# A change to a kernel

A Trainium2 kernel in raw Bass. Each change is traced through the code before it is run; then its result is given, and at the end why.

## The inputs

From the reference program:

~~~python
D_MODEL = 1024
BATCH = 1
SEQ = 128
DEPTH = 2
DEC_BATCH = 1
DEC_SEQ = 512
PAST_LEN = 128
GRID_W = 64
WIN_H = 8
WIN_W = 16
H_A = 8
HD_A = 64
A_WIDTH = H_A * HD_A
H_B = 4
HD_B = 128
B_WIDTH = H_B * HD_B
D_FF = 2816
N_MOD = 9
CHUNK = 128
Q_BLOCK = 128
ROPE_THETA = 10000.0
EPS = 1e-6
IN_COLS = 3 * A_WIDTH + 4 * B_WIDTH + 4 * H_B + 2 * D_MODEL
kernel_name = "hybrid_natten_mlstm_diffusion_step"
_drawn_inputs = setup_inputs
def setup_inputs(seed: int = 0) -> dict:
    key = jax.random.key(seed)
    ks = jax.random.split(key, 32)
    nrm = lambda k, shape, s=1.0: jax.random.normal(k, shape, jnp.float32) * s
    b_gates = jnp.concatenate([
        nrm(ks[24], (DEPTH, H_B), 0.1),
        3.0 + nrm(ks[25], (DEPTH, H_B), 0.5),
        nrm(ks[26], (DEPTH, H_B), 0.1),
        3.0 + nrm(ks[27], (DEPTH, H_B), 0.5)], axis=-1)
    return {
        "x_prompt": nrm(ks[0], (BATCH, SEQ, D_MODEL)),
        "x_sample": nrm(ks[1], (DEC_BATCH, DEC_SEQ, D_MODEL)),
        "cache_k": nrm(ks[2], (DEC_BATCH, DEPTH, PAST_LEN, H_A, HD_A)),
        "cache_v": nrm(ks[3], (DEC_BATCH, DEPTH, PAST_LEN, H_A, HD_A)),
        "state_C": nrm(ks[4], (DEC_BATCH, DEPTH, 2, H_B, HD_B, HD_B), 0.1),
        "state_n": nrm(ks[5], (DEC_BATCH, DEPTH, 2, H_B, HD_B), 0.3),
        "state_m": nrm(ks[6], (DEC_BATCH, DEPTH, 2, H_B), 0.5),
        "c": nrm(ks[7], (DEC_BATCH, D_MODEL)),
        "c_ctx": nrm(ks[8], (D_MODEL,)),
        "w_ada": nrm(ks[9], (DEPTH, D_MODEL, N_MOD * D_MODEL), D_MODEL ** -0.5),
        "b_ada": nrm(ks[10], (DEPTH, N_MOD * D_MODEL), 0.02),
        "g_norm": 1.0 + nrm(ks[11], (DEPTH, 3, D_MODEL), 0.05),
        "w_up1": nrm(ks[12], (DEPTH, D_MODEL, 2 * D_FF), D_MODEL ** -0.5),
        "w_dn1": nrm(ks[13], (DEPTH, D_FF, D_MODEL), D_FF ** -0.5),
        "w_in": nrm(ks[14], (DEPTH, D_MODEL, IN_COLS), D_MODEL ** -0.5),
        "b_gates": b_gates,
        "g_qn": 1.0 + nrm(ks[15], (DEPTH, HD_A), 0.05),
        "g_kn": 1.0 + nrm(ks[16], (DEPTH, HD_A), 0.05),
        "rpb": nrm(ks[17], (DEPTH, H_A, 2 * WIN_H - 1, 2 * WIN_W - 1), 0.1),
        "g_hn": 1.0 + nrm(ks[18], (DEPTH, B_WIDTH), 0.05),
        "w_pa": nrm(ks[19], (DEPTH, A_WIDTH, D_MODEL), A_WIDTH ** -0.5),
        "w_pb": nrm(ks[20], (DEPTH, B_WIDTH, D_MODEL), B_WIDTH ** -0.5),
        "w_o": nrm(ks[21], (DEPTH, D_MODEL, D_MODEL), D_MODEL ** -0.5),
        "w_up2": nrm(ks[22], (DEPTH, D_MODEL, 2 * D_FF), D_MODEL ** -0.5),
        "w_dn2": nrm(ks[23], (DEPTH, D_FF, D_MODEL), D_FF ** -0.5),
    }
def setup_inputs(seed=0):
    import zlib
    import numpy as np
    out = dict(_drawn_inputs(seed))
    spreads = {}
    factors = {'state_C': 4.77, 'state_n': 4.484, 'state_m': 8.0, 'g_qn': 8.0, 'rpb': 8.0, 'g_hn': 4.675}
    for name, (base, spread) in spreads.items():
        noise = np.random.default_rng([zlib.crc32(name.encode()), seed]).standard_normal(out[name].shape)
        drawn = base * np.exp(spread * noise) if base else spread * noise
        out[name] = __import__('jax').numpy.asarray(drawn.astype(out[name].dtype))
    for name, factor in factors.items():
        out[name] = (out[name] * factor).astype(out[name].dtype)
    return out
~~~

## The kernel

This version passes the check below. Parts that the changes do not touch are left out, as marked.

~~~python
from contextlib import ExitStack
import concourse.bass as bass
from concourse import mybir
F32 = mybir.dt.float32
F32R = mybir.dt.float32r
ACT = mybir.ActivationFunctionType
ALU = mybir.AluOpType
AX_X = mybir.AxisListType.X
P = 128
D_MODEL = 1024
KT = D_MODEL // P
DEPTH = 2
GRID_W = 64
NLAT = 512
NCTX = 128
NTOK = NLAT + NCTX
ROWS = NLAT // GRID_W
H_A, HD_A = 8, 64
H_B, HD_B = 4, 128
# ... lines 20 to 22 left out
T1 = 384
T2 = NTOK - T1
R1 = T1 // GRID_W
CH = NTOK // P
LCH = NLAT // P
FF_PARTS = (8, 8, 6)
assert sum(FF_PARTS) * P == D_FF
VW = HD_B + 1
ROWP = 36
# ... lines 32 to 36 left out
C_ID, C_SEL, C_ON, C_ROT, C_MASK, C_RESET = 0, 128, 256, 384, 512, 768
# ... lines 38 to 42 left out
ROW_STEPS, ROW_ABS, ROW_M = 18, 1, 8
NUM_FWD, NUM_BWD = 9, 10
NUM_STEPS = H_B * (NUM_FWD + NUM_BWD)
JOBS = N_MOD // 3
JOB_W = 3 * D_MODEL
# ... lines 48 to 55 stand in the diff
X_UPD = 2 * 3 * KT + KT
X_IN = 16
H_TILES = 4 * KT
def build(nc, io):
# ... lines 60 to 75 stand in the diff
        cond = sb("cond", [P, KT, 2])
        job_par = sb("job_par", [P, JOBS * DEPTH * (JOB_T + KT)])
        mod = sb("mod", [P, N_MOD * KT, 2])
# ... lines 79 to 83 left out
        def area(at, *shape):
            n = 1
            for s in shape:
                n *= s
            a = pool[:, at:at + n]
            if len(shape) == 2:
                return a.rearrange("p (a b) -> p a b", b=shape[1])
            if len(shape) == 3:
                return a.rearrange("p (a b c) -> p a b c", b=shape[1], c=shape[2])
            return a
# ... lines 94 to 97 left out
        qkv = area(0, 12, NTOK)
# ... lines 99 to 105 left out
        wt, st, hnum = area(5120, NTOK), area(5760, NTOK), area(6400, CH, VW)
        c_out = area(7045, 2, VW)
        v_aug = area(7680, CH, H_B, VW)
# ... lines 109 to 111 left out
        num, kw = area(15380, CH, VW), area(16025, CH, P)
        col = area(16665, 4, CH * ROWP)
        row_gate, row_m_rel = area(17408, NTOK), area(18048, NTOK)
        row_exp, row_lf, row_b, row_m = (area(12820 + i * NTOK, NTOK) for i in range(4))
        row_g, row_a, row_w = area(15380, NTOK), area(16020, NTOK), area(18688, NTOK)
# ... lines 117 to 123 stand in the diff
        head_sel = const[:, C_SEL:C_SEL + P].rearrange("p (t r) -> p t r", r=16)
        mean_ones = const[:, C_ON:C_ON + P]
        rot = const[:, C_ROT:C_ROT + P]
        mask = const[:, C_MASK:C_MASK + 2 * P].rearrange("p (a b) -> p a b", b=P)
        reset = const[:, C_RESET:C_RESET + NTOK]
        mprev, dec = small[:, 0:8], small[:, 8:48].rearrange("p (a b) -> p a b", b=CH)
        hss, den = small[:, 48:68], small[:, 68:73]
        gcols = col.rearrange("p k (c r) -> p k c r", r=ROWP)
        bank = [ctx.enter_context(nc.psum_tensor(f"pair{b}", [P, 3, 512], F32)) for b in range(2)]
# ... lines 133 to 138 stand in the diff
            return bank[b][:, 2, :].rearrange("p (a b) -> p a b", b=T2)
        def by_column(ap):
            return ap.rearrange("p (c r) -> p r c", r=ROWS)
# ... lines 142 to 149 left out
        lo_ready = [sem("lo_ready0"), sem("lo_ready1")]
        strip_done = [sem("strip_done0"), sem("strip_done1")]
        taken = [sem("taken0"), sem("taken1")]
# ... lines 153 to 160 left out
        h_scaled, h_hi_ready, h_lo_ready = (sem(s) for s in ("h_scaled", "h_hi_ready", "h_lo_ready"))
# ... lines 162 to 175 left out
        row_step, row_act = sem("row_step"), sem("row_act")
        cols_done, cols_ready = sem("cols_done"), sem("cols_ready")
        c_in = [sem("c_in0"), sem("c_in1")]
        kq_done, mb_done, mb_taken, wt_ready, st_ready, kw_ready, upd_done = (sem(s) for s in (
            "kq_done", "mb_done", "mb_taken", "wt_ready", "st_ready", "kw_ready", "upd_done"))
        intra_done, inter_done, c_step, num_step = sem("intra_done"), sem("inter_done"), sem("c_step"), sem("num_step")
# ... lines 182 to 195 stand in the diff
        def filled(l, pair):
            return l * PAIRS + pair + 2
        def ada_steps(l, j):
# ... lines 199 to 213 left out
        def settle(eng):
            eng.sem_inc(settled, 1)
        block = ctx.enter_context(nc.Block())
        @block.sync
        def _(sp):
            for s in range(2):
                sp.sem_inc(raw_free[s], 1)
            def load(s, l, use, src):
                sp.wait_ge(raw_free[s], l * SPLITS[s] + use + 1)
                sp.dma_start(w_raw[:, s, 0:src.shape[-1]], src).then_inc(landed[s], 16)
# ... lines 224 to 256 left out
            with sp.Fori(0, DEPTH) as l:
# ... lines 258 to 263 left out
                sp.wait_ge(mods, l * (3 * JOBS) + 9)
                for h in range(H_A):
                    if h >= 2:
                        sp.wait_ge(s_taken, l * NUNIT + (h - 1) * CH)
                    sp.dma_start(bias[:, 3 * (h % 2):3 * (h % 2) + 3, :],
                                 io["bias"][bass.ds(l, 1), h].rearrange("a p k n -> p (a k) n")
                                 ).then_inc(bias_in[h % 2], 16)
                with sp.Fori(1, INB_PAIRS) as i:
# ... lines 272 to 285 stand in the diff
                ffn(l, (F2 + 1, F2), io["up2"], io["dn2a"], io["dn2b"], (2,))
            sp.wait_ge(x_upd, X_IN + DEPTH * X_UPD)
            sp.dma_start(io["y"], x[:]).then_inc(out_done, 16)
            sp.wait_ge(out_done, 16)
            sp.wait_ge(kv_out, DEPTH * 32)
            sp.wait_ge(cout_out, DEPTH * 8 * 16)
            sp.wait_ge(m_out, DEPTH * 32)
        @block.gpsimd
        def _(po):
            def split_lo(s, l, n):
                po.wait_ge(hi_ready[s], l * SPLITS[s] + n + 1)
                nc.gpsimd.tensor_tensor(w_lo[:, s, :], w_raw[:, s, :], w_hi[:, s, :].bitcast(F32),
                                        ALU.subtract).then_inc(lo_ready[s], 1)
                po.wait_ge(lo_ready[s], l * SPLITS[s] + n + 1)
                po.sem_inc(raw_free[s], 1)
            with po.Fori(0, DEPTH) as l:
# ... lines 302 to 311 left out
                po.dma_start(io["new_v"][bass.ds(l, 1)].rearrange("a p f t -> p (a f) t"),
                             qkv[:, 8:12, NLAT:NTOK]).then_inc(kv_out, 16)
                for s in range(2):
                    split_lo(s, l, INB + 1 - s)
                po.wait_ge(at_done, (l + 1) * CH)
                settle(po)
                po.dma_start(pool[:, 10260:10260 + NTOK + NLAT], io["rope"]).then_inc(rope_in, 16)
                with po.Fori(1, INB_PAIRS) as i:
# ... lines 320 to 350 stand in the diff
        @block.scalar
        def _(ac):
            ac.dma_start(const[:], io["const"]).then_inc(const_in, 16)
            ac.dma_start(cond[:], io["cond"]).then_inc(const_in, 16)
            ac.dma_start(job_par[:], io["job_par"]).then_inc(const_in, 16)
            ac.dma_start(x[:], io["x"]).then_inc(x_upd, X_IN)
            for s in range(2):
                ac.sem_inc(strip_done[s], 1)
# ... lines 359 to 361 left out
            def split_hi(s, l, n):
                ac.wait_ge(strip_done[s], l * SPLITS[s] + n + 1)
                ac.wait_ge(landed[s], (l * SPLITS[s] + n) * 16 + 16)
                nc.scalar.activation(w_hi[:, s, :], w_raw[:, s, :], ACT.Copy).then_inc(hi_ready[s], 1)
# ... lines 366 to 429 left out
            with ac.Fori(0, DEPTH) as l:
# ... lines 431 to 489 left out
                nc.scalar.activation(col[:, 1, :], m1[:, 180:360], ACT.Exp).then_inc(cols_ready, 1)
                nc.scalar.activation(small[:, 8:48], m1[:, 360:400], ACT.Exp).then_inc(cols_ready, 1)
                nc.scalar.activation(col[:, 2, :], m2[:, 0:180], ACT.Exp).then_inc(cols_ready, 1)
                nc.scalar.activation(col[:, 3, :], m2[:, 180:360], ACT.Exp, scale=-1.0).then_inc(cols_ready, 1)
                ac.wait_ge(cols_ready, l * 5 + 5)
                for n in range(2 * H_B):
                    h, back = n // 2, n % 2
                    ac.wait_ge(mb_taken, (l * 8 + n + 1) * 2)
# ... lines 498 to 507 stand in the diff
                    ac.wait_ge(strip_done[1], filled(l, OB + p))
                    nc.scalar.activation(ob_sig[:, 2 * p:2 * p + 2, 0:T1], piece1(p), ACT.Sigmoid).then_inc(ob_done, 1)
                    nc.scalar.activation(ob_sig[:, 2 * p:2 * p + 2, T1:NTOK], piece2(p), ACT.Sigmoid)\
                        .then_inc(taken[p], 1)
                    ac.wait_ge(taken[p], fills(l, OB + p) + 1)
                    for t in range(2 * p, 2 * p + 2):
                        nc.scalar.activation(ob_sig[:, t, :], ob_sig[:, t, :], ACT.Copy,
# ... lines 515 to 534 stand in the diff
        @block.tensor
        def _(pe):
            def passes(s, k, t, out1, out2, xh, xl, begin, end, shared=False):
                w = slice(k * P, (k + 1) * P)
                for j, (a, b) in enumerate(((w_hi, xh), (w_hi, xl), (w_lo, xh))):
                    first, last = begin and j == 0, end and j == 2
                    nc.tensor.matmul(out1, a[:, s, w], b[:, t, 0:T1], start=first, stop=last)
                    mm = nc.tensor.matmul(out2, a[:, s, w], b[:, t, T1:NTOK], start=first and not (shared and s == 1),
                                          stop=last and not (shared and s == 0))
                return mm
            def strip(s, l, n, out1, out2, xh, xl, tiles):
                pe.wait_ge(lo_ready[s], l * SPLITS[s] + n + 1)
                for k, t in enumerate(tiles):
                    mm = passes(s, k, t, out1, out2, xh, xl, k == 0, k == len(tiles) - 1)
                mm.then_inc(strip_done[s], 1)
            def pair(l, at, pos, xh, xl, tiles, ready=None, extra=0, q=0, tiles1=None):
                b = at % 2
                pe.wait_ge(taken[b], q + fills(l, at))
                out = [(bank[b][:, s, 0:T1], bank[b][:, 2, s * T2:(s + 1) * T2]) for s in range(2)]
                before = [q * 2 + (at + (extra if s == 0 else 0)) for s in range(2)]
                if ready is None:
                    for s in range(2):
                        strip(s, l, before[s], *out[s], xh, xl, tiles1 if s and tiles1 else tiles)
                    return
                for s in range(2):
                    pe.wait_ge(lo_ready[s], l * SPLITS[s] + before[s] + 1)
                for k in tiles:
                    pe.wait_ge(h_lo_ready, ready + (k + 1))
                    for s in range(2):
                        mm = passes(s, k, k, *out[s], xh, xl, k == 0, k == len(tiles) - 1, True)
                        if k == len(tiles) - 1:
                            mm.then_inc(strip_done[s], 1)
# ... lines 567 to 612 left out
            with pe.Fori(0, DEPTH) as l:
# ... lines 614 to 679 left out
                def weighted(u):
# ... lines 681 to 688 left out
                    for j in js:
                        mm = nc.tensor.matmul(pb[:, 1 + u % 2, 0:HD_A], p_t[:, u % 2, j * P:(j + 1) * P], values[j],
# ... lines 691 to 700 left out
                for c in range(CH):
                    if c >= 2:
                        pe.wait_ge(at_lo, l * CH + c - 1)
                    for f in range(4):
                        mm = nc.tensor.transpose(pa[:, c % 2, f * P:(f + 1) * P], att[:, c, f * P:(f + 1) * P], ident)
# ... lines 706 to 713 stand in the diff
                    nc.tensor.matmul(pa[:, t % 2, :], rot, qkv[:, t, 0:NLAT], start=True, stop=True)\
                        .then_inc(rot_done, 1)
                pe.wait_ge(rope_step, l * 24 + 24)
                for c in range(CH):
                    if c >= 2:
                        pe.wait_ge(kt_taken, l * CH + c - 1)
                    for h in range(H_B):
                        mm = nc.tensor.transpose((pa[:, 2, :], pb[:, 0, :])[c % 2][:, h * P:(h + 1) * P],
                                                 qkv[:, 4 + h, c * P:(c + 1) * P], ident)
                    mm.then_inc(kt_done, 1)
                for c in range(CH):
                    if c >= 2:
                        pe.wait_ge(va_taken, l * CH + c - 1)
                    for h in range(H_B):
                        mm = nc.tensor.transpose((pb[:, 1, :], pb[:, 2, :])[c % 2][:, h * P:(h + 1) * P],
# ... lines 729 to 732 left out
                rows = slice(0, ROWP)
                for out, pairs_ in ((m1, (row_g, row_a)), (m2, (row_w, row_m))):
                    for j, r in enumerate(pairs_):
                        for c in range(CH):
                            at = (j * CH + c) * ROWP
                            mm = nc.tensor.transpose(out[:, at:at + ROWP], r[rows, c * P:(c + 1) * P],
                                                     ident[rows, 0:ROWP])
                    if out is m1:
                        for n in range(2 * H_B):
                            e = P - 1 if n % 2 == 0 else 0
                            pick = ident[rows, row_of(n):row_of(n) + 1].broadcast_to([ROWP, P])
                            ends = row_a[rows, :].rearrange("p (c t) -> p c t", t=P)[:, :, e]
                            mm = nc.tensor.matmul(m1[:, 360 + n * CH:360 + (n + 1) * CH], pick, ends, start=True, stop=True)
                    mm.then_inc(cols_done, 1)
                pe.wait_ge(kt_taken, l * CH + CH)
# ... lines 748 to 753 stand in the diff
                    rest = 1 if n % 2 == 0 else 0
                    if n >= 1:
                        pe.wait_ge(num_step, steps_before(l, n - 1) + 5)
                        pe.wait_ge(cout_ready, g)
                    if n % 2 == 0:
                        for c in range(CH):
                            cc = slice(c * P, (c + 1) * P)
                            out = pa[:, 0, cc] if c < LCH else pa[:, 1, 0:P]
                            mm = nc.tensor.matmul(out, qkv[:, 4 + h, cc], qkv[:, h, cc], start=True, stop=True)
# ... lines 763 to 791 stand in the diff
                    pair(l, OB + p, p, h_hi, h_lo, range(KT), None, 1)
                pe.wait_ge(hb_step, l * 3 + 3)
                for c in range(CH):
                    if c >= 2:
                        pe.wait_ge(ht_prod, l * CH + c - 1)
# ... lines 797 to 806 stand in the diff
        @block.vector
        def _(dv):
            dv.sem_inc(g_lo_ready, 2)
            dv.sem_inc(ty_step, 1)
# ... lines 811 to 940 left out
            with dv.Fori(0, DEPTH) as l:
# ... lines 942 to 1006 left out
                with dv.Fori(0, INB_PAIRS // 2) as q:
                    for b in range(2):
                        dv.wait_ge(strip_done[1], q * 2 + filled(l, INB + b))
                        nc.vector.tensor_copy(qkv[:, bass.ds(q * 4 + 2 * b, 2), 0:T1], piece1(b))
                        nc.vector.tensor_copy(qkv[:, bass.ds(q * 4 + 2 * b, 2), T1:NTOK], piece2(b)).then_inc(taken[b], 1)
                dv.wait_ge(rope_in, l * 16 + 16)
                for t in range(8):
                    r, sc = l * 24 + 3 * t, 1.0 if t < 4 else HD_B ** -0.5
                    dv.wait_ge(rot_done, l * 8 + t + 1)
                    if t >= 2:
                        dv.wait_ge(rope_step, r - 3)
# ... lines 1018 to 1025 stand in the diff
                    nc.vector.tensor_tensor(qkv[:, t, 0:NLAT], qkv[:, t, 0:NLAT], rtmp[:, t % 2, :], ALU.add)\
                        .then_inc(rope_step, 1)
                dv.wait_ge(rope_step, l * 24 + 24)
                at = [l * ROW_STEPS]
                def step(ins):
                    ins.then_inc(row_step, 1)
                    at[0] = at[0] + 1
                    dv.wait_ge(row_step, at[0])
# ... lines 1034 to 1064 left out
                step(v.tensor_tensor(chunks(row_w[r0, :]), chunks(row_g[r0, :]),
                                     chunks(row_m_rel[r0, :])[:, :, P - 1:P].broadcast_to([ROWP, CH, P]), ALU.subtract))
                step(v.tensor_tensor(chunks(row_w[rb, :]), chunks(row_g[rb, :]),
# ... lines 1068 to 1084 stand in the diff
                                    gcols[:, 2, :, r:r + 1].broadcast_to([P, CH, P]), ALU.mult).then_inc(kw_ready, 1)
                    dv.wait_ge(upd_done, g + 1)
                    dv.wait_ge(c_in[n % 2], (l * 4 + n // 2) * 16 + 16)
                    for j in range(3):
                        if j >= 1:
                            dv.wait_ge(c_step, g * 3 + j)
                        v.scalar_tensor_tensor(c_seq[n % 2][:, j + 1, :], c_seq[n % 2][:, j, :], dec[:, n, order[j]:order[j] + 1],
                                               m1[:, j * VW:(j + 1) * VW], ALU.mult, ALU.add).then_inc(c_step, 1)
# ... lines 1093 to 1096 left out
                    v.tensor_tensor(st[:, 0:NLAT], wt[:, 0:NLAT], pa[:, 0, :], ALU.mult).then_inc(st_ready, 1)
                    v.tensor_tensor(st[:, NLAT:NTOK], wt[:, NLAT:NTOK], pa[:, 1, 0:P], ALU.mult).then_inc(st_ready, 1)
                    s0 = steps_before(l, n)
                    dv.wait_ge(intra_done, g + 1)
                    dv.wait_ge(inter_done, g + 1)
# ... lines 1102 to 1121 stand in the diff
                    dv.wait_ge(num_step, s0 + 6)
                    v.tensor_tensor(den, den, num[:, :, HD_B], ALU.max).then_inc(num_step, 1)
                    dv.wait_ge(num_step, s0 + 7)
                    v.reciprocal(den, den).then_inc(num_step, 1)
                    dv.wait_ge(num_step, s0 + 8)
                    out = hb[:, :, h * P:(h + 1) * P] if back == 0 else hnum[:, :, 0:HD_B]
                    if n == 0:
                        dv.wait_ge(m_out, l * 32 + 32)
                    v.tensor_tensor(out, num[:, :, 0:HD_B], den[:, :, None].broadcast_to([P, CH, HD_B]), ALU.mult)\
                        .then_inc(num_step, 1)
                    if back:
# ... lines 1133 to 1138 stand in the diff
                v.tensor_reduce(hss, pool[:, 10260:12820].rearrange("p (a b) -> p a b", b=P), AX_X, ALU.add)\
                    .then_inc(hb_step, 1)
                dv.wait_ge(hb_act, l * 2 + 2)
                hb20 = pool[:, 12820:15380].rearrange("p (a b) -> p a b", b=P)
                v.tensor_tensor(hb20, hb20, hss[:, :, None].broadcast_to([P, CH * H_B, P]), ALU.mult).then_inc(hb_step, 1)
# ... lines 1144 to 1151 stand in the diff
                    if c >= 2:
                        dv.wait_ge(ht_lo, l * CH + c - 1)
                    v.tensor_tensor(hbt[:, c % 2, :].rearrange("p (f t) -> p f t", f=4),
                                    (m1, m2)[c % 2][:, 0:512].rearrange("p (f t) -> p f t", f=4),
                                    ob_sig[:, :, c * P:(c + 1) * P], ALU.mult).then_inc(ht_prod, 1)
# ... lines 1157 to 1175 stand in the diff
def kernel(x_prompt, x_sample, cache_k, cache_v, state_C, state_n, state_m, c, c_ctx,
           w_ada, b_ada, g_norm, w_up1, w_dn1, w_in, b_gates, g_qn, g_kn, rpb, g_hn,
           w_pa, w_pb, w_o, w_up2, w_dn2):
# ... lines 1179 to 1183 left out
    def strips(w):
        w = A(w)
        l, k, n = w.shape
        return w.reshape(l, k // P, P, n // P, P).transpose(0, 3, 2, 1, 4).reshape(l, n // P, P, k)
# ... lines 1188 to 1190 left out
    def interleave(a, b):
        return np.stack([a, b], axis=2).reshape(a.shape[0], -1, *a.shape[2:])
# ... lines 1193 to 1195 left out
    def down(w):
        w, out, r = A(w), [], 0
        for n in FF_PARTS:
            out.append(strips(w[:, r:r + n * P]))
            r += n * P
        return np.concatenate(out[:2], axis=1), out[2]
# ... lines 1202 to 1208 stand in the diff
        wg[:, :, to:to + H_B] = win[:, :, aw + bw + j * H_B:aw + bw + (j + 1) * H_B]
    par = np.zeros((DEPTH, P, N_PAR), f32)
    par[:, :, P_GQK] = np.tile(A(g_qn), (1, 2))
    par[:, :, P_GQK + 1] = np.tile(A(g_kn), (1, 2))
    par[:, :, P_GHN:P_BG] = columns(g_hn, H_B)
    for to, j in gate_at:
# ... lines 1215 to 1226 left out
    pick = (np.arange(16)[:, None] == np.arange(1024)[None] // HD_A).astype(f32)
    const[:, C_ON:C_ON + P] = 1.0 / D_MODEL
    half = HD_B // 2
# ... lines 1230 to 1262 left out
    arrays = {
        "x": xs.T.reshape(KT, P, NTOK).transpose(1, 0, 2),
        "cond": np.stack([A(c)[0].reshape(KT, P).T, A(c_ctx).reshape(KT, P).T], axis=2),
        "const": const, "pick": pick, "rope": rope, "par": par, "bias": bias,
        "cache_k": A(cache_k)[0].reshape(DEPTH, P, 4, P).transpose(0, 3, 2, 1),
# ... lines 1268 to 1274 stand in the diff
            "new_c": (DEPTH, P, 2 * H_B, VW), "new_m": (DEPTH, 2, H_B, 1)}
    nc = bacc.Bacc("TRN2", target_bir_lowering=False, num_devices=1)
    io, feed = {}, {}
    for name, a in arrays.items():
        a = np.ascontiguousarray(a)
        feed[f"in_{name}"] = a
        io[name] = nc.dram_tensor(f"in_{name}", a.shape, F32, kind="ExternalInput").ap()
    for name, shape in outs.items():
        io[name] = nc.dram_tensor(f"out_{name}", shape, F32, kind="ExternalOutput").ap()
# ... lines 1284 to 1293 left out
~~~

## The check

Each version is built for the chip and then run in the instruction-level simulator with its race detector on. The run must end, and the outputs must be finite and agree with the reference within bounds. A version can fail by a data race, a semaphore race, a deadlock, NaN or inf, wrong values, a read of memory that it has not written, or a refusal by the build. The simulator fills memory that was never written with NaN and refuses most reads of bytes that still belong to an earlier tile.

## Change 1, to the kernel above

~~~diff
--- before.py
+++ after.py
@@ -48,8 +48,8 @@
 JOB_PARTS = JOB_W // 1024
 JOB_T = JOB_W // P
 FFN_PAIRS = D_FF // P + 3 * KT // 2
-INA_PAIRS, INB_PAIRS, OB_PAIRS, Y_PAIRS, O_PAIRS = 6, 6, 2, 2 * KT, KT // 2
-MIX_PAIRS = INA_PAIRS + INB_PAIRS + OB_PAIRS + Y_PAIRS + O_PAIRS
+INA_PAIRS, INB_PAIRS, YA_PAIRS, OB_PAIRS, YB_PAIRS, O_PAIRS = 6, 6, KT, 2, KT, KT // 2
+MIX_PAIRS = INA_PAIRS + INB_PAIRS + YA_PAIRS + OB_PAIRS + YB_PAIRS + O_PAIRS
 PAIRS = 2 * FFN_PAIRS + MIX_PAIRS
 SPLITS = (PAIRS + 1, PAIRS)
 BUF = PAIRS // 2
@@ -60,16 +60,22 @@
     with ExitStack() as ctx:
         def sb(name, shape, dt=F32):
             return ctx.enter_context(nc.sbuf_tensor(name, shape, dt))
+        def shared(name, shape):
+            with nc.sbuf_tensor(name + "32", shape, F32) as scratch:
+                pass
+            return sb(name, shape, F32R), scratch
         def sem(name):
             return ctx.enter_context(nc.semaphore(name))
         x = sb("x", [P, KT, NTOK])
         h_hi = sb("h_hi", [P, KT, NTOK], F32R)
         h_lo = sb("h_lo", [P, KT, NTOK], F32R)
-        g_hi = sb("g_hi", [P, 8, NTOK], F32R)
-        g_lo = sb("g_lo", [P, 8, NTOK], F32R)
+        g_hi, g_hi32 = shared("g_hi", [P, 8, NTOK])
+        g_lo, g_lo32 = shared("g_lo", [P, 8, NTOK])
         w_raw = sb("w_raw", [P, 2, 1024])
         w_hi = sb("w_hi", [P, 2, 1024], F32R)
         w_lo = sb("w_lo", [P, 2, 1024], F32R)
+        with nc.sbuf_tensor("b_hi", [P, H_B, NTOK], F32R) as b_hi, nc.sbuf_tensor("b_lo", [P, H_B, NTOK], F32R) as b_lo:
+            pass
         pool = sb("pool", [P, 19328])
         const = sb("const", [P, N_CONST])
         par = sb("par", [P, N_PAR])
@@ -117,7 +123,7 @@
         rtmp = area(12820, 2, NLAT)
         c_seq = [area(17408, LCH, VW), area(18688, LCH, VW)]
         hsq = area(10260, CH, 512)
-        ob_sig, y = area(0, H_B, NTOK), area(2560, KT, NTOK)
+        ob_sig = area(5120, H_B, NTOK)
         br_sig, ty = area(7680, 2, NTOK), area(8960, 2, NTOK)
         hbt = area(10260, 2, 512)
         ident, one = const[:, C_ID:C_ID + P], const[:, C_ONE:C_ONE + 1]
@@ -133,6 +139,8 @@
         m1 = ctx.enter_context(nc.psum_tensor("m1", [P, 512], F32))
         m2 = ctx.enter_context(nc.psum_tensor("m2", [P, 512], F32))
         pa, pb = bank
+        def y(d):
+            return (g_hi32 if d < 4 else g_lo32)[:, 4 + d % 4, :]
         def piece1(b):
             return bank[b][:, 0:2, 0:T1]
         def piece2(b):
@@ -182,14 +190,15 @@
         cout_ready, cout_out, m_out = sem("cout_ready"), sem("cout_out"), sem("m_out")
         hb_step, hb_act = sem("hb_step"), sem("hb_act")
         ht_done, ht_prod, ht_hi, ht_lo = (sem(s) for s in ("ht_done", "ht_prod", "ht_hi", "ht_lo"))
-        ob_done, br_done, ty_step = sem("ob_done"), sem("br_done"), sem("ty_step")
+        ob_done, ga_done, br_done, ty_step = sem("ob_done"), sem("ga_done"), sem("br_done"), sem("ty_step")
         out_done = sem("out_done")
         F1 = 0
         INA = FFN_PAIRS
         INB = INA + INA_PAIRS
-        OB = INB + INB_PAIRS
-        YS = OB + OB_PAIRS
-        OS = YS + Y_PAIRS
+        YA = INB + INB_PAIRS
+        OB = YA + YA_PAIRS
+        YB = OB + OB_PAIRS
+        OS = YB + YB_PAIRS
         F2 = OS + O_PAIRS
         def fills(l, pair):
             return l * BUF + pair // 2 + 1
@@ -272,14 +281,13 @@
                     for s in range(2):
                         load(s, l, INB + 1 - s + i,
                              io["w_in"][l, bass.ds(i * 2 + 12 + s, 1), :, :].rearrange("a p n -> p (a n)"))
+                def gated(first, gate_strips, out_strips):
+                    with sp.Fori(0, KT) as d:
+                        load(0, l, d + (first + 1), io["w_in"][l, bass.ds(d + gate_strips, 1), :, :].rearrange("a p n -> p (a n)"))
+                        load(1, l, d + first, io["w_pab"][l, bass.ds(d + out_strips, 1), :, :].rearrange("a p n -> p (a n)"))
+                gated(YA, 28, 0)
                 stream(l, OB_PAIRS, (OB + 1, OB), io["w_in"][:, 24:28])
-                with sp.Fori(0, KT) as d:
-                    for s in range(2):
-                        load(s, l, d * 2 + (YS + 1 - s),
-                             io["w_in"][l, bass.ds(d * 2 + 28 + s, 1), :, :].rearrange("a p n -> p (a n)"))
-                    for s in range(2):
-                        load(s, l, d * 2 + (YS + 2 - s),
-                             io["w_pab"][l, bass.ds(d * 2 + s, 1), :, :].rearrange("a p n -> p (a n)"))
+                gated(YB, 28 + KT, KT)
                 stream(l, O_PAIRS, (OS + 1, OS), io["w_o"])
                 sp.wait_ge(ht_lo, (l + 1) * CH)
                 settle(sp)
@@ -320,31 +328,35 @@
                     for s in range(2):
                         split_lo(s, l, i + INB + 1 - s)
                 for s in range(2):
-                    split_lo(s, l, OB + 1 - s)
+                    split_lo(s, l, YA + 1 - s)
                 po.wait_ge(row_step, l * ROW_STEPS + ROW_M)
                 settle(po)
                 po.dma_start(io["new_m"][bass.ds(l, 1), 0].rearrange("a h o -> (a h) o"),
                              row_m[0:H_B, NTOK - 1:NTOK]).then_inc(m_out, 16)
                 po.dma_start(io["new_m"][bass.ds(l, 1), 1].rearrange("a h o -> (a h) o"),
                              row_m[32:32 + H_B, NLAT:NLAT + 1]).then_inc(m_out, 16)
-                for n in range(2 * H_B):
-                    if n < 2:
-                        po.wait_ge(cols_done, (l + 1) * 2)
-                        po.wait_ge(row_step, (l + 1) * ROW_STEPS)
-                    else:
-                        po.wait_ge(inter_done, l * 8 + n - 1)
+                po.wait_ge(cols_done, (l + 1) * 2)
+                po.wait_ge(row_step, (l + 1) * ROW_STEPS)
+                def load_state(n):
                     settle(po)
                     po.dma_start(c_seq[n % 2][:, 0:1, :], io["state_c"][bass.ds(l, 1), :, n, :]
                                  .rearrange("a p n -> p a n")).then_inc(c_in[n % 2], 16)
+                def store_state(n):
+                    po.wait_ge(cout_ready, l * 8 + n + 1)
+                    settle(po)
+                    po.dma_start(io["new_c"][bass.ds(l, 1), :, n, :].rearrange("a p n -> p a n"),
+                                 c_out[:, n % 2:n % 2 + 1, :]).then_inc(cout_out, 16)
+                load_state(0)
+                load_state(1)
+                for n in range(2 * H_B):
+                    if 1 <= n < 2 * H_B - 1:
+                        po.wait_ge(inter_done, l * 8 + n)
+                        load_state(n + 1)
                     if n >= 1:
-                        po.wait_ge(cout_ready, l * 8 + n)
-                        settle(po)
-                        po.dma_start(io["new_c"][bass.ds(l, 1), :, n - 1, :].rearrange("a p n -> p a n"),
-                                     c_out[:, (n - 1) % 2:(n - 1) % 2 + 1, :]).then_inc(cout_out, 16)
-                po.wait_ge(cout_ready, l * 8 + 8)
-                settle(po)
-                po.dma_start(io["new_c"][bass.ds(l, 1), :, 7, :].rearrange("a p n -> p a n"),
-                             c_out[:, 1:2, :]).then_inc(cout_out, 16)
+                        store_state(n - 1)
+                    for s in range(2):
+                        split_lo(s, l, YA + n + 2 - s)
+                store_state(2 * H_B - 1)
                 with po.Fori(1, PAIRS - OB) as i:
                     for s in range(2):
                         split_lo(s, l, i + OB + 1 - s)
@@ -498,10 +510,16 @@
                     for c in range(CH):
                         nc.scalar.activation(wt[:, c * P:(c + 1) * P], wt[:, c * P:(c + 1) * P], ACT.Exp, scale=-1.0,
                                              bias=gcols[:, 0, c, 32 * back + h:32 * back + h + 1]).then_inc(wt_ready, 1)
+                    ac.wait_ge(strip_done[0], l * SPLITS[0] + (YA + n + 3))
+                    nc.scalar.activation(y(n)[:, 0:T1], pb[:, 0, 0:T1], ACT.Sigmoid)
+                    nc.scalar.activation(y(n)[:, T1:NTOK], pb[:, 2, 0:T2], ACT.Sigmoid).then_inc(ga_done, 1)
+                    for s in range(2):
+                        split_hi(s, l, YA + n + 1 + 1 - s)
                 ac.wait_ge(hb_step, l * 3 + 2)
                 nc.scalar.activation(hss, hss, ACT.Ln, scale=1.0 / HD_B, bias=eps).then_inc(hb_act, 1)
                 ac.wait_ge(hb_act, l * 2 + 1)
                 nc.scalar.activation(hss, hss, ACT.Exp, scale=-0.5).then_inc(hb_act, 1)
+                ac.wait_ge(cout_out, (l + 1) * 2 * H_B * 16)
                 for p in range(OB_PAIRS):
                     for s in range(2):
                         split_hi(s, l, OB + p + 1 + 1 - s)
@@ -515,20 +533,19 @@
                                              scale=par[:, P_GHN + t:P_GHN + t + 1]).then_inc(ob_done, 1)
                 for c in range(CH):
                     ac.wait_ge(ht_prod, l * CH + c + 1)
-                    nc.scalar.activation(g_hi[:, 4:8, c * P:(c + 1) * P],
+                    nc.scalar.activation(b_hi[:, :, c * P:(c + 1) * P],
                                          hbt[:, c % 2, :].rearrange("p (f t) -> p f t", f=4), ACT.Copy).then_inc(ht_hi, 1)
-                with ac.Fori(0, KT) as d:
-                    for s in range(2):
-                        split_hi(s, l, d * 2 + (YS + 1 + 1 - s))
-                    ac.wait_ge(strip_done[1], d * 2 + filled(l, YS))
-                    ac.wait_ge(taken[1], d + fills(l, YS + 1))
-                    nc.scalar.activation(br_sig[:, :, 0:T1], piece1(0), ACT.Sigmoid).then_inc(br_done, 1)
-                    nc.scalar.activation(br_sig[:, :, T1:NTOK], piece2(0), ACT.Sigmoid).then_inc(taken[0], 1)
-                    for s in range(2):
-                        split_hi(s, l, d * 2 + (YS + 2 + 1 - s))
+                with ac.Fori(0, KT // 2) as q:
+                    for b in range(2):
+                        ac.wait_ge(strip_done[1], q * 2 + filled(l, YB + b))
+                        ac.wait_ge(ty_step, (q * 2 + l * KT) * 2 + (2 * b + 1))
+                        nc.scalar.activation(br_sig[:, b, 0:T1], bank[b][:, 0, 0:T1], ACT.Sigmoid)
+                        nc.scalar.activation(br_sig[:, b, T1:NTOK], bank[b][:, 2, 0:T2], ACT.Sigmoid).then_inc(br_done, 1)
+                        for s in range(2):
+                            split_hi(s, l, q * 2 + (YB + b + 1 + 1 - s))
                 for k in range(KT):
-                    ac.wait_ge(ty_step, (l * KT + k + 1) * 2 + 1)
-                    nc.scalar.activation(h_hi[:, k, :], y[:, k, :], ACT.Copy).then_inc(h_hi_ready, 1)
+                    ac.wait_ge(ty_step, (l * KT + KT) * 2 + 1)
+                    nc.scalar.activation(h_hi[:, k, :], y(k), ACT.Copy).then_inc(h_hi_ready, 1)
                 last_pairs(l, (OS + 2, OS + 1), l * 3 + 2, l * X_UPD + X_IN + 3 * KT)
                 norm(l, 2)
                 ffn(l, F2, 1, 1, True)
@@ -706,8 +723,8 @@
                     mm.then_inc(at_done, 1)
                 pe.wait_ge(at_lo, l * CH + CH)
                 pairs(l, INB, INB_PAIRS, h_hi, h_lo, range(KT), None, 1)
-                pe.wait_ge(taken[0], fills(l, OB - 2) + 1)
-                pe.wait_ge(taken[1], fills(l, OB - 1) + 1)
+                pe.wait_ge(taken[0], fills(l, YA - 2) + 1)
+                pe.wait_ge(taken[1], fills(l, YA - 1) + 1)
                 for t in range(8):
                     if t >= 2:
                         pe.wait_ge(rope_step, l * 24 + 3 * (t - 2) + 1)
@@ -748,6 +765,21 @@
                 pe.wait_ge(va_taken, l * CH + CH)
                 pe.wait_ge(ones_set, l + 1)
                 pe.wait_ge(cols_ready, l * 5 + 5)
+                def ya_gate(n, ks):
+                    at = YA + n
+                    if ks[0] == 0:
+                        pe.wait_ge(lo_ready[0], l * SPLITS[0] + (at + 2))
+                        if n >= 1:
+                            pe.wait_ge(taken[(at - 1) % 2], fills(l, at - 1) + 1)
+                        settle(pe)
+                    for k in ks:
+                        mm = passes(0, k, k, pb[:, 0, 0:T1], pb[:, 2, 0:T2], h_hi, h_lo, k == 0, k == KT - 1)
+                    if ks[-1] == KT - 1:
+                        mm.then_inc(strip_done[0], 1)
+                def ya_out(n):
+                    pe.wait_ge(ga_done, l * KT + n + 1)
+                    strip(1, l, YA + n, pb[:, 1, 0:T1], pb[:, 2, T2:2 * T2], g_hi, g_lo, range(4))
+                inter = pa[:, 2, 0:3 * VW]
                 for n in range(2 * H_B):
                     h, g = n // 2, l * 8 + n
                     order = range(LCH) if n % 2 == 0 else range(LCH - 1, -1, -1)
@@ -763,29 +795,29 @@
                         mm.then_inc(kq_done, 1)
                     pick = ident[rows, row_of(n):row_of(n) + 1].broadcast_to([ROWP, P])
                     nc.tensor.matmul(pa[:, 2, :], pick, row_m_rel[rows, 0:NLAT], start=True, stop=True)
-                    nc.tensor.matmul(pb[:, 0, 0:P], pick, row_m_rel[rows, NLAT:NTOK], start=True, stop=True)\
+                    nc.tensor.matmul(pa[:, 1, P:2 * P], pick, row_m_rel[rows, NLAT:NTOK], start=True, stop=True)\
                         .then_inc(mb_done, 1)
+                    ya_gate(n, range(0, KT // 2))
                     pe.wait_ge(kw_ready, g + 1)
                     for j, c in enumerate(order[0:3]):
                         nc.tensor.matmul(m1[:, j * VW:(j + 1) * VW], kw[:, c, :], v_aug[:, c, h, :], start=True, stop=True)
-                    nc.tensor.matmul(pb[:, 2, 2 * VW:3 * VW], kw[:, LCH, :], v_aug[:, LCH, h, :], start=True, stop=True)\
+                    nc.tensor.matmul(m2[:, 2 * VW:3 * VW], kw[:, LCH, :], v_aug[:, LCH, h, :], start=True, stop=True)\
                         .then_inc(upd_done, 1)
-                    pe.wait_ge(c_in[n % 2], (l * 4 + n // 2) * 16 + 16)
+                    ya_gate(n, range(KT // 2, KT))
                     pe.wait_ge(mb_taken, g * 2 + 2)
-                    c0 = order[0]
-                    nc.tensor.matmul(pb[:, 0, P:P + VW], qkv[:, h, c0 * P:(c0 + 1) * P], c_seq[n % 2][:, 0, :],
-                                     start=True, stop=True)
+                    pe.wait_ge(c_step, g * 3 + 3)
                     pe.wait_ge(st_ready, g * 2 + 2)
                     for c in range(CH):
-                        out = pb[:, 1, c * VW:(c + 1) * VW] if c < 3 else pb[:, 2, (c - 3) * VW:(c - 2) * VW]
+                        out = m1[:, c * VW:(c + 1) * VW] if c < 3 else m2[:, (c - 3) * VW:(c - 2) * VW]
                         mm = nc.tensor.matmul(out, st[:, c * P:(c + 1) * P], v_aug[:, c, h, :], start=True, stop=True)
                     mm.then_inc(intra_done, 1)
-                    for j in range(1, LCH):
+                    pe.wait_ge(c_in[n % 2], (l * 4 + n // 2) * 16 + 16)
+                    for j in range(LCH):
                         c = order[j]
-                        pe.wait_ge(c_step, g * 3 + j)
-                        mm = nc.tensor.matmul(m2[:, (c - rest) * VW:(c - rest + 1) * VW], qkv[:, h, c * P:(c + 1) * P],
-                                              c_seq[n % 2][:, j, :], start=True, stop=True)
+                        out = inter[:, (c - rest) * VW:(c - rest + 1) * VW] if j else pa[:, 1, 2 * P:2 * P + VW]
+                        mm = nc.tensor.matmul(out, qkv[:, h, c * P:(c + 1) * P], c_seq[n % 2][:, j, :], start=True, stop=True)
                     mm.then_inc(inter_done, 1)
+                    ya_out(n)
                 pe.wait_ge(num_step, l * NUM_STEPS + NUM_STEPS)
                 pe.wait_ge(cout_ready, l * 8 + 8)
                 for p in range(OB_PAIRS):
@@ -797,10 +829,12 @@
                     for f in range(H_B):
                         mm = nc.tensor.transpose((m1, m2)[c % 2][:, f * P:(f + 1) * P], hb[:, c, f * P:(f + 1) * P], ident)
                     mm.then_inc(ht_done, 1)
-                with pe.Fori(0, KT) as d:
-                    pair(l, YS, 0, h_hi, h_lo, range(KT), None, 1, d)
-                    pe.wait_ge(ht_lo, l * CH + CH)
-                    pair(l, YS + 1, 1, g_hi, g_lo, range(4), None, 1, d, tiles1=range(4, 8))
+                with pe.Fori(0, KT // 2) as q:
+                    for b in range(2):
+                        pe.wait_ge(taken[b], q + fills(l, YB + b))
+                        strip(0, l, q * 2 + (YB + b + 1), bank[b][:, 0, 0:T1], bank[b][:, 2, 0:T2], h_hi, h_lo, range(KT))
+                        pe.wait_ge(ht_lo, l * CH + CH)
+                        strip(1, l, q * 2 + (YB + b), bank[b][:, 1, 0:T1], bank[b][:, 2, T2:2 * T2], b_hi, b_lo, range(4))
                 pairs(l, OS, O_PAIRS, h_hi, h_lo, range(KT), l * H_TILES + 2 * KT, 1)
                 norm(l, 2)
                 ffn(l, F2, 1, 1, (2,))
@@ -1018,8 +1052,8 @@
                     nc.vector.scalar_tensor_tensor(rtmp[:, t % 2, :], pa[:, t % 2, :], sc, sin, ALU.mult, ALU.mult)\
                         .then_inc(rope_step, 1)
                     if t == 0:
-                        dv.wait_ge(taken[0], fills(l, OB - 2) + 1)
-                        dv.wait_ge(taken[1], fills(l, OB - 1) + 1)
+                        dv.wait_ge(taken[0], fills(l, YA - 2) + 1)
+                        dv.wait_ge(taken[1], fills(l, YA - 1) + 1)
                     nc.vector.scalar_tensor_tensor(qkv[:, t, :], qkv[:, t, :], sc, cos, ALU.mult, ALU.mult)\
                         .then_inc(rope_step, 1)
                     dv.wait_ge(rope_step, r + 2)
@@ -1068,17 +1102,25 @@
                                      chunks(row_m_rel[rb, :])[:, :, 0:1].broadcast_to([ROWP - 32, CH, P]), ALU.subtract))
                 dv.wait_ge(kt_taken, l * CH + CH)
                 dv.wait_ge(cols_ready, l * 5 + 5)
+                def ya(n):
+                    dv.wait_ge(strip_done[1], filled(l, YA + n))
+                    dv.wait_ge(ga_done, l * KT + n + 1)
+                    v.tensor_tensor(y(n)[:, 0:T1], y(n)[:, 0:T1], pb[:, 1, 0:T1], ALU.mult)
+                    v.tensor_tensor(y(n)[:, T1:NTOK], y(n)[:, T1:NTOK], pb[:, 2, T2:2 * T2], ALU.mult)\
+                        .then_inc(taken[(YA + n) % 2], 1)
                 for n in range(2 * H_B):
                     h, back, g, r = n // 2, n % 2, l * 8 + n, row_of(n)
                     order = range(LCH) if back == 0 else range(LCH - 1, -1, -1)
                     rest = 1 - back
                     mk = mask[:, back:back + 1, :]
+                    if n >= 1:
+                        ya(n - 1)
                     dv.wait_ge(mb_done, g + 1)
                     if n >= 1:
                         dv.wait_ge(st_ready, g * 2)
                     v.tensor_tensor(chunks(wt[:, 0:NLAT]), chunks(pa[:, 2, :]), mk.broadcast_to([P, LCH, P]), ALU.add)\
                         .then_inc(mb_taken, 1)
-                    v.tensor_tensor(wt[:, NLAT:NTOK], pb[:, 0, 0:P], mask[:, back, :], ALU.add).then_inc(mb_taken, 1)
+                    v.tensor_tensor(wt[:, NLAT:NTOK], pa[:, 1, P:2 * P], mask[:, back, :], ALU.add).then_inc(mb_taken, 1)
                     if n >= 1:
                         dv.wait_ge(upd_done, g)
                     v.tensor_tensor(kw, k_tok[:, :, h * P:(h + 1) * P],
@@ -1102,20 +1144,20 @@
                     if n >= 1:
                         dv.wait_ge(num_step, s0)
                     c0 = order[0]
-                    v.tensor_tensor(num[:, rest:rest + 3, :], m2[:, 0:3 * VW].rearrange("p (c d) -> p c d", d=VW),
+                    v.tensor_tensor(num[:, rest:rest + 3, :], pa[:, 2, 0:3 * VW].rearrange("p (c d) -> p c d", d=VW),
                                     gcols[:, 1, rest:rest + 3, r:r + 1].broadcast_to([P, 3, VW]), ALU.mult).then_inc(num_step, 1)
-                    v.tensor_scalar(num[:, c0, :], pb[:, 0, P:P + VW], gcols[:, 1, c0, r:r + 1], None, ALU.mult)\
+                    v.tensor_scalar(num[:, c0, :], pa[:, 1, 2 * P:2 * P + VW], gcols[:, 1, c0, r:r + 1], None, ALU.mult)\
                         .then_inc(num_step, 1)
                     dv.wait_ge(num_step, s0 + 2)
-                    v.tensor_tensor(num[:, 0:3, :], num[:, 0:3, :], pb[:, 1, 0:3 * VW].rearrange("p (c d) -> p c d", d=VW),
+                    v.tensor_tensor(num[:, 0:3, :], num[:, 0:3, :], m1[:, 0:3 * VW].rearrange("p (c d) -> p c d", d=VW),
                                     ALU.add).then_inc(num_step, 1)
-                    v.tensor_tensor(num[:, 3, :], num[:, 3, :], pb[:, 2, 0:VW], ALU.add).then_inc(num_step, 1)
-                    v.tensor_copy(num[:, LCH, :], pb[:, 2, VW:2 * VW]).then_inc(num_step, 1)
+                    v.tensor_tensor(num[:, 3, :], num[:, 3, :], m2[:, 0:VW], ALU.add).then_inc(num_step, 1)
+                    v.tensor_copy(num[:, LCH, :], m2[:, VW:2 * VW]).then_inc(num_step, 1)
                     if n >= 2:
                         dv.wait_ge(cout_out, (g - 1) * 16)
                     else:
                         dv.wait_ge(ones_set, l + 1)
-                    v.tensor_copy(c_out[:, n % 2, :], pb[:, 2, 2 * VW:3 * VW]).then_inc(cout_ready, 1)
+                    v.tensor_copy(c_out[:, n % 2, :], m2[:, 2 * VW:3 * VW]).then_inc(cout_ready, 1)
                     dv.wait_ge(num_step, s0 + 5)
                     v.scalar_tensor_tensor(den, num[:, :, HD_B], -1.0, gcols[:, 3, :, r], ALU.mult, ALU.max)\
                         .then_inc(num_step, 1)
@@ -1133,6 +1175,7 @@
                         dv.wait_ge(num_step, s0 + 9)
                         hh = hb[:, :, h * P:(h + 1) * P]
                         v.tensor_tensor(hh, hh, out, ALU.add).then_inc(num_step, 1)
+                ya(2 * H_B - 1)
                 dv.wait_ge(num_step, l * NUM_STEPS + NUM_STEPS)
                 v.tensor_tensor(hsq, hb, hb, ALU.mult).then_inc(hb_step, 1)
                 dv.wait_ge(hb_step, l * 3 + 1)
@@ -1144,8 +1187,8 @@
                 dv.wait_ge(hb_step, l * 3 + 3)
                 def h_low(c):
                     dv.wait_ge(ht_hi, l * CH + c + 1)
-                    v.tensor_tensor(g_lo[:, 4:8, c * P:(c + 1) * P], hbt[:, c % 2, :].rearrange("p (f t) -> p f t", f=4),
-                                    g_hi[:, 4:8, c * P:(c + 1) * P].bitcast(F32), ALU.subtract).then_inc(ht_lo, 1)
+                    v.tensor_tensor(b_lo[:, :, c * P:(c + 1) * P], hbt[:, c % 2, :].rearrange("p (f t) -> p f t", f=4),
+                                    b_hi[:, :, c * P:(c + 1) * P].bitcast(F32), ALU.subtract).then_inc(ht_lo, 1)
                 dv.wait_ge(ob_done, l * 6 + 6)
                 for c in range(CH):
                     dv.wait_ge(ht_done, l * CH + c + 1)
@@ -1157,19 +1200,22 @@
                     if c >= 1:
                         h_low(c - 1)
                 h_low(CH - 1)
-                dv.wait_ge(cout_out, (l + 1) * 2 * H_B * 16)
-                settle(dv)
-                with dv.Fori(0, KT) as d:
-                    dv.wait_ge(strip_done[1], d * 2 + filled(l, YS + 1))
-                    dv.wait_ge(taken[0], d + fills(l, YS) + 1)
-                    dv.wait_ge(ty_step, (l * KT + d) * 2 + 1)
-                    v.tensor_tensor(ty[:, :, 0:T1], piece1(1), br_sig[:, :, 0:T1], ALU.mult).then_inc(ty_step, 1)
-                    v.tensor_tensor(ty[:, :, T1:NTOK], piece2(1), br_sig[:, :, T1:NTOK], ALU.mult).then_inc(taken[1], 1)
-                    dv.wait_ge(taken[1], d + (fills(l, YS + 1) + 1))
-                    v.tensor_tensor(y[:, bass.ds(d, 1), :], ty[:, 0:1, :], ty[:, 1:2, :], ALU.add).then_inc(ty_step, 1)
+                for half, mem in enumerate((g_hi32, g_lo32)):
+                    settle(dv)
+                    with dv.Fori(0, 2) as q:
+                        for b in range(2):
+                            at, ys = half * 4 + b, mem[:, bass.ds(q * 2 + (4 + b), 1), :]
+                            dv.wait_ge(strip_done[1], q * 2 + filled(l, YB + at))
+                            dv.wait_ge(br_done, q * 2 + (l * KT + (at + 1)))
+                            dv.wait_ge(ty_step, (q * 2 + l * KT) * 2 + (2 * at + 1))
+                            v.tensor_tensor(ty[:, b, 0:T1], bank[b][:, 1, 0:T1], br_sig[:, b, 0:T1], ALU.mult).then_inc(ty_step, 1)
+                            v.tensor_tensor(ty[:, b, T1:NTOK], bank[b][:, 2, T2:2 * T2], br_sig[:, b, T1:NTOK], ALU.mult)\
+                                .then_inc(taken[b], 1)
+                            dv.wait_ge(taken[b], q + (fills(l, YB + at) + 1))
+                            v.tensor_tensor(ys, ys, ty[:, b:b + 1, :], ALU.add).then_inc(ty_step, 1)
                 for k in range(KT):
                     dv.wait_ge(h_hi_ready, l * H_TILES + 2 * KT + k + 1)
-                    v.tensor_tensor(h_lo[:, k, :], y[:, k, :], h_hi[:, k, :].bitcast(F32), ALU.subtract).then_inc(h_lo_ready, 1)
+                    v.tensor_tensor(h_lo[:, k, :], y(k), h_hi[:, k, :].bitcast(F32), ALU.subtract).then_inc(h_lo_ready, 1)
                 add_pairs(l, OS, l * X_UPD + (X_IN + 3 * KT), 1, l * 3 + 2)
                 norm(l, 2)
                 ffn(l, F2, 1, (2,))
@@ -1202,7 +1248,7 @@
     win = A(w_in)
     aw, bw = 3 * H_A * HD_A, 4 * H_B * HD_B
     s_main, s_br = strips(win[:, :, :aw + bw]), strips(win[:, :, aw + bw + 4 * H_B:])
-    w_in_s = np.concatenate([s_main, interleave(s_br[:, :KT], s_br[:, KT:])], axis=1)
+    w_in_s = np.concatenate([s_main, s_br], axis=1)
     gate_at = [(0, 0), (FROW, 1), (32, 2), (FROW + 32, 3)]
     wg = np.zeros((DEPTH, D_MODEL, P), f32)
     for to, j in gate_at:
@@ -1268,7 +1314,7 @@
         "cache_v": A(cache_v)[0].reshape(DEPTH, P, H_A * HD_A),
         "state_c": state.reshape(DEPTH, P, 2 * H_B, VW),
         "w_ada": ada, "job_par": job_par, "up1": up(w_up1), "dn1a": ff1, "dn1b": ff1b, "wg": strips(wg)[:, 0],
-        "w_in": w_in_s, "w_pab": interleave(strips(w_pa), strips(w_pb)), "w_o": strips(w_o),
+        "w_in": w_in_s, "w_pab": np.concatenate([strips(w_pa), strips(w_pb)], axis=1), "w_o": strips(w_o),
         "up2": up(w_up2), "dn2a": ff2, "dn2b": ff2b,
     }
     outs = {"y": (P, KT, NTOK), "new_k": (DEPTH, P, 4, NCTX), "new_v": (DEPTH, P, 4, NCTX),
~~~

### Trace

1. Hunks in order.
 - Constants: `YA_PAIRS` = 8, `YB_PAIRS` = 8.
 - Allocation: `shared` gives fp32 aliases of `g_hi`/`g_lo`; `b_hi`, `b_lo` are allocated and freed just before `pool`.
 - Views: `ob_sig` goes to pool word 5120; `y(d)` goes to tiles 4..7 of `g_hi32`/`g_lo32`.
 - Names: `ga_done` is new; pair offsets are YA, OB, YB.
 - SP: `gated` loads replace the y loads.
 - GpSimd: state loads, state stores and splits are interleaved.
 - ScalarE: gate sigmoid into `y(n)`, a `cout_out` wait, a new YB loop.
 - TensorE: `ya_gate`, `ya_out`; updates and intra in m1/m2, inter in pa; a new YB loop.
 - VectorE: `ya`, moved PSUM reads, `b_lo`, a YB accumulate loop; its `cout_out` wait is removed.
 - Host: strips are concatenated, not interleaved.

2. Counts. Old mix: 6+6+2+16+4 = 34. New: 6+6+8+2+8+4 = 34. FFN_PAIRS = 22+12 = 34, so PAIRS = 102, BUF = 51, SPLITS = (103, 102). YA = 46, OB = 54, YB = 56, OS = 64, F2 = 68. YA, OB and YB are even, so `bank[b]` and `taken[b]` parities hold.

3. Aliases. `b_hi` and `b_lo` take 4*640*4 = 10240 bytes each, pool words 0..2559 and 2560..5119. `ob_sig` is 5120..7679, disjoint from both and from `br_sig` at 7680. The peak does not grow. `b_hi` is written as F32R by ScalarE and `b_lo` by VectorE before TensorE reads them behind `ht_lo`. `y` lies in tiles 4..7, while `ya_out` reads `g_hi`, `g_lo` over `range(4)`.

4. Weights. aw+bw = 3584 columns = 28 strips. Branch A gates are 28..35 and B gates 36..43, matching `gated(YA, 28, 0)` and `gated(YB, 28 + KT, KT)`. `w_pab` strips 0..7 are pa and 8..15 pb, so both follow the new concatenation.

5. Split sequence. GpSimd: `YA + 1 - s` gives (47, 46); n=0 gives (48, 47); n=3 gives (51, 50); n=7 gives (55, 54) = (OB+1, OB). The Fori from 1 starts at (56, 55) and ends at (102, 101), all indices of a layer. ScalarE uses the same YA+n+2-s, then OB+p+2-s up to (57, 56), then YB up to (65, 64), where `last_pairs(OS+2, OS+1)` resumes. ScalarE's split of (47, 46) lies in left-out lines; the old code needed the same next pair there.

6. `strip_done[0]` starts at 1 and has one extra strip per layer. Gate n=0 is index 47; after it the count is 49 = YA+n+3, ScalarE's wait. n=7 gives 56. `strip_done[1]` after YA+n is YA+n+2 = `filled`. Both match.

7. Could the four engines deadlock? At n=0 TensorE posts `mb_done`, half a gate, then waits `kw_ready`; VectorE's printed waits there do not need the gate. The gate ends, ScalarE finishes `wt`, then the sigmoid, then `ga_done`; TensorE's `ya_out(0)` waits `ga_done` 1. ScalarE's `split_hi(1, YA+1)` waits for that strip, and GpSimd then splits 48 and 47 for n=1. At n=4 GpSimd waits `inter_done` 4 (four earlier trips) and `cout_ready` 4, both met without its own splits of n=4. `load_state(n)` was issued at trip n-1. At n=7 no load is issued. VectorE's `ya(n-1)` needs only `strip_done[1]` and `ga_done` of the previous trip. No cycle.

8. PSUM in the mLSTM loop. The gate fills pb0 and pb2[0:256]; the output fills pb1 and pb2[256:512]. The second group's start clears bank 2's bits, but the gate group is complete by then. `pe.wait_ge(ga_done, l * KT + n + 1)` keeps TensorE off bank 2 while ScalarE reads. The next gate waits `taken[(at - 1) % 2]`; n=3 has at = 49 and waits `taken[0]` for pair 48. Between gate halves only m1 and m2 are written, so no open group is cleared.

9. Does intra in m1 overwrite updates still being read? `pe.wait_ge(c_step, g * 3 + 3)` precedes it, 3 for g=0 and 24 for g=7. m2[258:387] keeps the last update, since intra writes 0:258 and start clears bits only. VectorE copies it after `intra_done`; the next trip waits `cout_ready` g and num_step +5, covering every m1, m2 and pa read.

10. Inter writes pa2[0:387] and pa1[256:385]. `mb_taken` g*2+2 frees the broadcasts of `row_m_rel`, and `st_ready` g*2+2 ends VectorE's reads of pa0 and pa1[0:128]. Slots (c-rest) are 0,1,2 forward and 2,1,0 backward. `c_in` is waited before j=0, and c_step covers j=1..3.

11. State DMAs. Reloading `c_seq[(n+1)%2]` waits `inter_done` l*8+n, so trip n-1's readers and VectorE's writes before them are done. VectorE's `cout_out` wait of (g-1)*16 can coincide with the next store in flight. The Trainium skill's DMA page warns about sharing one semaphore between in-flight DMAs. Before the change, GpSimd also issued store n-1 after `cout_ready` l*8+n, with the same VectorE wait. That overlap is not new, though the page does not make it safe.

12. The removed VectorE `cout_out` wait guarded old y, 2560..7679, over c_out at 7045. Now `ob_sig` covers c_out, and ScalarE waits `(l + 1) * 2 * H_B * 16` first. VectorE learns of it through `ob_done`, before the next layer's c_out writes. `ob_sig` also covers wt, st and hnum; OB strips follow TensorE's full `num_step` wait.

13. Could `b_hi` be overwritten early by a load after `ht_lo`? On SP that wait follows all OS loads; their `raw_free` chain requires earlier strips to have finished, hence YB. qkv readers under `b_hi` ended before `num_step`.

14. YB. Pair d needs `ty_step` 1+2(8l+d): d=0 gives 1, d=5 (half=1, q=0, b=1, at=5) gives 11, d=7 gives 15; ScalarE's formula agrees. `br_done` is d+1. VectorE increments `taken[b]` only after `br_done`, so TensorE cannot refill under either reader. `ys` indices 4+b+2q cover 4..7 in each memory. VectorE's reread of `ya` data is behind strips that waited on those `taken` counts.

15. `ya` increments only on its second instruction, as does the gate sigmoid. Each is an in-order stream; the Trainium skill's PSUM page calls the ScalarE and VectorE queues strict FIFO, and attached increments fire at completion. The printed qkv copies rely on the same order.

16. End. ScalarE waits for `ty_step` 17 in layer 0 before `h_hi` is overwritten, so all gate reads of it are over. VectorE's `h_lo` follows `h_hi_ready`. Each `ya` instruction has one PSUM input; shapes agree.

17. No fault is found. The riskiest access is TensorE writing pb bank 2 beside the gate half, closed by the `ga_done` wait. What remains is the aliasing and the left-out ScalarE lines. The forecast is a pass.

Verdict before the run: it passes the check (chance of passing: 83 in 100).

### Result

The version failed with a semaphore race.

~~~text
SemaphoreRace: DVE (I-12949) waits for semaphore $194 cout_out >= 16, which can be met by Pool (I-1250) (incremented it to 16) and also by Pool (I-1274) (incremented it to 32): on hardware the wait may pass after either.
~~~

## Trying a fix

Step 11 saw the overlap and let it pass. VectorE's wait `cout_out >= 16` is that of layer 0, `n` = 2: `(g - 1) * 16`. Pool's two increments, to 16 and to 32, are those of stores 0 and 1. `store_state(1)` waits only for `cout_ready` 2, given by VectorE's copy of `n` = 1, before that wait. So store 1's increment is ordered neither after the wait nor after store 0's. The same holds for each later pair of stores in a layer. The old stores had this order too; likely the added `ya(n - 1)` and gate work, which delay VectorE's wait, exposed it. A repair can order each store after its predecessor's completion. One wait in `store_state` does so and leaves every count unchanged; split semaphores would touch three more waits.

~~~diff
--- before.py
+++ after.py
@@ -344,4 +344,6 @@
                 def store_state(n):
                     po.wait_ge(cout_ready, l * 8 + n + 1)
+                    if n >= 1:
+                        po.wait_ge(cout_out, (l * 8 + n) * 16)
                     settle(po)
                     po.dma_start(io["new_c"][bass.ds(l, 1), :, n, :].rearrange("a p n -> p a n"),
~~~

Store `n` now follows the full count `(l * 8 + n) * 16`, so its increment comes after all that VectorE's wait counts. Store 0 of layer 1 follows ScalarE's wait for 128 through `ob_done` and `cout_ready`. No cycle arises: the awaited store was issued a trip earlier and needs nothing further. The remaining risk is a second race or a wrong value that this stop hid, in the YB loop or the aliased buffers. Chance of passing: 77 in 100.

The patched version passed the check.

The run confirms that ordering the stores removes the race; the patched version was not run on a chip. The patch cures the fault and gives up the overlap of consecutive stores. "each later pair" is too wide: VectorE has no such wait for stores 6 and 7. The added gate work as what exposed the race was a guess that no run tested; it passes over Pool's changed order of loads and stores.

## Why change 1 failed

The deciding rule is this: where several DMAs in flight share a semaphore, and no other wait has already shown the waiting engine that the counted increments are complete, an increment that a wait for a count did not count is safe only if it is ordered after the wait or after the increments counted.

The change reordered Pool's queue. Before, store 0 was issued in trip 1 and load 2 in trip 2. Now trip 1 runs `load_state(n + 1)` before `store_state(n - 1)`, so load 2 precedes store 0. VectorE's earlier `c_in` wait for 32 used to concern a DMA issued after store 0; now it says nothing of that store. That this satisfied the checker before is likely, not shown by a run.

A chip could be harmed (not run). The Trainium skill's DMA page says two in-flight DMAs sharing a semaphore can fill a count with mixed engine completions, here eight engines twice, while others still read slot 0 of `c_out`.

The trace in hindsight. Step 11 went wrong. It saw that VectorE's wait of (g-1)*16 "can coincide with the next store in flight", cited the page's warning, and then set it aside with "That overlap is not new, though the page does not make it safe". Step 17 then found no fault. Step 11 assumed that an unchanged wait keeps its protection.

The GpSimd hunk shows what had changed around it: the removed loop issued load n, then store n-1; the new one issues load n+1, then store n-1. The old order leaned on the queue: load 2, for which VectorE's `c_in` wait stood, was issued after store 0. Writing both issue orders side by side, with both possible increments for the wait of 16, would have found the fault. The patched version orders the stores by a wait on the one before, and so does not lean on the queue.

To carry over. When a change moves DMAs or the waits around them, list for every wait on a semaphore shared by several in-flight DMAs which increments can meet it, and which other wait used to order them. Either a wait for each DMA before the next is issued, or one semaphore per buffer slot with the next increment gated behind the wait, closes the question.
